# A change to a kernel

A Trainium2 kernel in Tile for eight cores. Each change is traced through the code before it is run; then its result is given, and at the end why.

## The inputs

From the reference program:

~~~python
D_MODEL = 1024
BATCH = 1
SEQ = 512
DEPTH = 2
MIX_WIDTH = D_MODEL
ATTN_HEADS = 8
ATTN_HEAD_DIM = 64
ATTN_DIM = ATTN_HEADS * ATTN_HEAD_DIM
CONV_DIM = D_MODEL // 4
CONV_WIDTH = 3
POOL_WINDOWS = (2, 4, 8, 16)
N_POOL_GROUPS = len(POOL_WINDOWS)
POOL_DIM = D_MODEL // 4
POOL_GD = POOL_DIM // N_POOL_GROUPS
D_FF = 2816
Q_BLOCK = 128
RMS_EPS = 1e-6
SPLIT_SIZES = (ATTN_DIM, ATTN_DIM, ATTN_DIM, CONV_DIM, CONV_DIM, CONV_DIM, POOL_DIM)
IN_PROJ_WIDTH = sum(SPLIT_SIZES)
SPLIT_POINTS = tuple(int(v) for v in np.cumsum(SPLIT_SIZES)[:-1])
kernel_name = "hybrid_sbattn_shortconv_pool_macaron"
_drawn_inputs = setup_float32
def setup_float32(seed: int = 0) -> dict:
    key = jax.random.key(0)
    ks = jax.random.split(key, 11)
    f32 = jnp.float32
    x = jax.random.normal(ks[0], (BATCH, SEQ, D_MODEL), f32)
    norm_g = 1.0 + 0.05 * jax.random.normal(ks[1], (DEPTH, 6, D_MODEL), f32)
    ffn_w_gate = jax.random.normal(ks[2], (DEPTH, 2, D_MODEL, D_FF), f32) * D_MODEL ** -0.5
    ffn_w_up = jax.random.normal(ks[3], (DEPTH, 2, D_MODEL, D_FF), f32) * D_MODEL ** -0.5
    ffn_w_down = jax.random.normal(ks[4], (DEPTH, 2, D_FF, D_MODEL), f32) * D_FF ** -0.5
    w_in = jax.random.normal(ks[5], (DEPTH, D_MODEL, IN_PROJ_WIDTH), f32) * D_MODEL ** -0.5
    conv_w = jax.random.normal(ks[6], (DEPTH, CONV_WIDTH, CONV_DIM), f32) * CONV_WIDTH ** -0.5
    pool_w = jax.random.normal(ks[7], (DEPTH, N_POOL_GROUPS, POOL_GD, POOL_GD), f32) * POOL_GD ** -0.5
    pool_scale = 1.0 + 0.05 * jax.random.normal(ks[8], (DEPTH, POOL_DIM), f32)
    w_out = jax.random.normal(ks[9], (DEPTH, MIX_WIDTH, D_MODEL), f32) * MIX_WIDTH ** -0.5
    return {"x": x, "norm_g": norm_g, "ffn_w_gate": ffn_w_gate, "ffn_w_up": ffn_w_up,
            "ffn_w_down": ffn_w_down, "w_in": w_in, "conv_w": conv_w, "pool_w": pool_w,
            "pool_scale": pool_scale, "w_out": w_out}
def setup_float32(seed=0):
    import zlib
    import numpy as np
    out = dict(_drawn_inputs(seed))
    spreads = {}
    factors = {}
    for name, (base, spread) in spreads.items():
        noise = np.random.default_rng([zlib.crc32(name.encode()), seed]).standard_normal(out[name].shape)
        drawn = base * np.exp(spread * noise) if base else spread * noise
        out[name] = __import__('jax').numpy.asarray(drawn.astype(out[name].dtype))
    for name, factor in factors.items():
        out[name] = (out[name] * factor).astype(out[name].dtype)
    return out
def setup_inputs():
    return {k: jnp.asarray(v).astype(jnp.bfloat16) for k, v in setup_float32(0).items()}
~~~

## The kernel

This version passes the check below. Parts that the changes do not touch are left out, as marked.

~~~python
import numpy as np
import ml_dtypes
from concourse import mybir
import concourse.bass as bass
BF = mybir.dt.bfloat16
F32 = mybir.dt.float32
AF = mybir.ActivationFunctionType
ALU = mybir.AluOpType
GROUPS = [list(range(8))]
CORES = ("core_a", "core_b", "hbm")
D = 1024
SEQ = 512
EPS = 1e-6
RC = 128
NCH = SEQ // RC
F = RC // 8
FTS = (128, 128, 96)
NEG = -1.0e6
RS = 6.75
# ... lines 20 to 30 left out
def _tables():
# ... lines 32 to 34 left out
    ident = (s == q).astype(np.float32)
    ones = np.full((128, 128), RS / D, np.float32)
    mask = np.where(q < s, 0.0, NEG).astype(np.float32)
    common = np.concatenate([ident, ones, mask], 1).astype(bf)
    eps = np.zeros((128, 2, F), np.float64)
    for j, k2 in enumerate((4.0, 1.0)):
        eps[1:, j] = np.float64(bf(8 * k2 * EPS))
        eps[0, j] = D * k2 * EPS - eps[1:, j].sum(0)
    common = np.concatenate([common, eps.reshape(128, 2 * F).astype(bf)], 1)
    bands = []
    for w in (2, 4, 8, 16):
        inside = ((s <= q) & (s > q - w)).astype(np.float32)
        first = inside / np.minimum(q + 1, w) - ident
        diag = inside / w - ident
        prev = ((s - 128) > q - w).astype(np.float32) / w
        bands.append(np.stack([first, diag, prev], 1))
# ... lines 51 to 98 stand in the diff
        self.eng, self.cost, self.deps, self.fn = eng, cost, deps, fn
        self.alloc, self.free, self.ready = alloc, free, ready
        self.users, self.left, self.prio, self.done, self.inst, self.gate = [], 0, 0.0, None, None, None
class Plan:
    SAME = {"PE": 0, "ACT": 130, "DVE": 127, "POOL": 130}
    LAG = {"PE": 197, "ACT": 200, "DVE": 180, "AG": 0, "RS": 0, "LD": 0, "POOL": 200, "OUT": 0, "LD0": 0}
    def __init__(self, rings):
        self.ops, self.rings, self.rank = [], rings, 0
    def add(self, eng, cost, deps, fn, alloc=None, free=None, ready=0):
        deps = [d for d in deps if d is not None]
        op = Op(eng, cost, deps, fn, alloc, free, ready)
        for d in deps:
            d.users.append(op)
        op.marks = getattr(fn, '__name__', '') in ('sig', 'vcopy', 'ev', 'sq0', 'keep', 'atcopy')
        op.left, op.rank = len(deps), self.rank
        self.ops.append(op)
        return op
    def order(self):
        for op in reversed(self.ops):
            lat = {"AG": 1900, "RS": 3200}.get(op.eng, op.cost + 150)
            op.prio = lat + max([u.prio for u in op.users], default=0.0)
# ... lines 120 to 126 stand in the diff
            if op.free is not None:
                frees.setdefault(op.free, []).append(op)
        avail = [op for op in self.ops if op.left == 0]
        out = []
        while avail:
            can, sends = [], 1e12
            for op in [max(avail, key=lambda o: o.score)] if ORDER else avail:
                unit = {"AG": "POOL", "RS": "POOL", "LD": "DMA", "LD0": "DMA"}.get(op.eng, op.eng)
                t = op.ready
                for d in op.deps:
                    t = max(t, d.done + (self.SAME if d.eng == op.eng else self.LAG)[d.eng])
                if op.alloc:
                    tag = op.alloc[0]
# ... lines 140 to 157 left out
            t0 = min(t for t, _ in can)
            t, op = max(((t, op) for t, op in can if t <= t0 + (40 if op.eng in ("PE", "DVE", "ACT") else 0)),
                        key=lambda z: z[1].score)
# ... lines 161 to 195 left out
def act(n):
    return 51 + 0.835 * n
def dve(n):
    return 69 + 1.04 * n
def mm(k, n=128):
    return k * n * 0.516
def kernel(tc, ins, outs):
    nc = tc.nc
    out = outs[0]
    pid = nc.partition_id()
# ... lines 206 to 209 left out
    def name(s):
        uid[0] += 1
        return f"{s}_{uid[0]}"
# ... lines 213 to 217 left out
    with tc.sbuf_pool(name="wts", bufs=1) as wp, tc.sbuf_pool(name="acts", bufs=2) as ap, \
# ... lines 219 to 223 left out
        ident, ones, maskneg = (common[:, j * 128:(j + 1) * 128] for j in range(3))
        epsv = common[:, 384:384 + 2 * F].rearrange("p (a f) -> p a f", f=F)
        graw = wp.tile([96, 128], BF, name="graw")
        xown = wp.tile([64, D], BF, name="xown")
# ... lines 228 to 230 left out
        def ffn_loads(l, i):
            wg = wp.tile([128, 8, 384], BF, name=f"wg{l}{i}")
            wu = wp.tile([128, 8, 384], BF, name=f"wu{l}{i}")
            wd = wp.tile([128, 3, D], BF, name=f"wd{l}{i}")
            nc.gpsimd.memset(wg[:, :, 352:384], 0.0)
            nc.gpsimd.memset(wu[:, :, 352:384], 0.0)
            W["f", l, i] = (wg, wu, wd)
            r = []
            for w, src in ((wg, ins["ffn_w_gate"]), (wu, ins["ffn_w_up"])):
                v = src[l, i].rearrange("(t p) f -> p t f", p=128)
                for h in range(2):
                    r.append([(w[:, 4 * h:4 * h + 4, 0:352], v[:, 4 * h:4 * h + 4, :])])
            r.append([(wd[:, 0, :], ins["ffn_w_down"][l, i, 0:128, :])])
            r.append([(wd[:, 1, :], ins["ffn_w_down"][l, i, 128:256, :]),
                      (wd[0:96, 2, :], ins["ffn_w_down"][l, i, 256:352, :])])
            return r
        def mix_loads(l):
            win = wp.tile([128, 8, 320], BF, name=f"win{l}")
            wo = wp.tile([128, D], BF, name=f"wo{l}")
            wpo = wp.tile([64, D], BF, name=f"wpo{l}")
            pw = wp.tile([32, 64], BF, name=f"pw{l}")
            psc = wp.tile([64, 1], BF, name=f"psc{l}")
            cwr = wp.tile([128, 3], BF, name=f"cwr{l}")
            W["m", l] = (win, wo, wpo, pw, psc, cwr)
            src = ins["w_in"][l].rearrange("(t p) c -> p t c", p=128)
            r, col = [], 0
            for off, n in ((0, 64), (512, 64), (2048, 32), (1536, 32), (1792, 32), (1024, 64), (2304, 32)):
                r.append([(win[:, :, col:col + n], src[:, :, bass.ds(pid * n + off, n)])])
                col += n
            r.append([(wo[0:64, :], ins["w_out"][l, bass.ds(pid * 64, 64), :]),
                      (wo[96:128, :], ins["w_out"][l, bass.ds(pid * 32 + 512, 32), :])])
            r.append([(wpo[:], ins["w_out"][l, bass.ds((pid // 2) * 64 + 768, 64), :]),
                      (pw[:], ins["pool_w"][l, 0]),
                      (psc[:], ins["pool_scale"][l].rearrange("(d o) -> d o", o=1)),
                      (cwr[64:96, :], ins["conv_w"][l, :, bass.ds(pid * 32, 32)].rearrange("k c -> c k"))])
            return r
        def load(piece, gate=None):
            for o, i_ in piece:
                after(nc.sync.dma_start(out=o, in_=i_), gate)
# ... lines 270 to 282 stand in the diff
            Pst[c] = ap.tile([128, RC * (c + 1) + 1], F32, tag=f"P{c}", bufs=1, name=f"P{c}")
            nc.gpsimd.memset(Pst[c][:, RC * (c + 1):RC * (c + 1) + 1], 1.0)
        ub = {}
        for c in range(NCH):
            ub[c] = wp.tile([128, RC + 2], BF, name=f"u{c}")
        nc.gpsimd.memset(ub[0][64:96, 0:2], 0.0)
        def bank(tag, dt=F32):
            return pp.tile([128, 512 if dt == F32 else 1024], dt, tag=tag, bufs=RINGS[tag], name=name(tag))
        RINGS = {"T": 6, "st": 1}
        plan = Plan(RINGS)
        add = plan.add
        I32 = mybir.dt.int32
        def rsq(y, mp, w, v, dep, free=None, cost=None):
            n = cost or dve(F)
            d = add("DVE", n, [dep], lambda: nc.vector.tensor_scalar(
                y().bitcast(I32), mp().bitcast(I32), -0.5, RMAGIC, ALU.mult, ALU.add))
            d = add("DVE", n, [d], lambda: nc.vector.tensor_tensor(w(), y(), y(), op=ALU.mult))
            d = add("DVE", n, [d], lambda: nc.vector.tensor_tensor(w(), w(), mp(), op=ALU.mult))
            d = add("DVE", n, [d], lambda: nc.vector.scalar_tensor_tensor(v(), w(), RB, w(), ALU.add, ALU.mult))
            return add("DVE", n, [d], lambda: nc.vector.scalar_tensor_tensor(y(), v(), RD, y(), ALU.add, ALU.mult), free=free)
        g = wp.tile([128, 12, 8], F32, name="g")
# ... lines 304 to 313 stand in the diff
        ms = [msall[:, c * F:(c + 1) * F] for c in range(NCH)]
        xready, msready = {}, {}
        loaded = {}
        def gather(c, hn, ft):
            def ag():
                nxt = ap.tile([128, 8, 8 * F], BF, tag=f"hT{c}", name=name("hT"))
                with tc.collective(replica_groups=GROUPS, shared_outs=[nxt[:]], sems=1, stream=f"c{c}") as cc:
                    (recv,) = cc.sems
                    inc = cc.remote_dma_broadcast_einops(nxt[:], hn()[:], remote_sem=recv, repeat="R p e -> S p R e")
                    cc.wait_inc(recv, inc, acquire=[nxt[:]])
                hT[c] = (nxt, ft)
            return ag
        def first_norm():
            tmp = {}
            def tr():
                tmp["xp"] = bank("T", BF)[:, 0:512].rearrange("p (t c f) -> p t c f", c=NCH, f=F)
                for t in range(8):
# ... lines 331 to 372 stand in the diff
            pscf = wp.tile([64, 1], F32, name=f"pscf{l}")
            cw = wp.tile([128, 3], F32, name=f"cw{l}")
            dg = wp.tile([128, 3, 32], BF, name=f"dg{l}")
            pwT = wp.tile([64, 32], BF, name=f"pwTs{l}")
            tmp = {}
            def tr():
                tmp["t"] = t = bank("T", BF)
                nc.tensor.transpose(t[0:64, 0:32], pw[:], ident[0:32, 0:32])
            def fold(h):
                def fn():
                    tmp[h] = u = bank("T")
                    nc.tensor.matmul(u[64:96, :], pwT[:], wpo[:, h * 512:(h + 1) * 512], start=True, stop=True)
                return fn
            d0 = add("DVE", 70, fed, lambda: nc.vector.tensor_copy(pscf[:], psc[:]), ready=at)
            d1 = add("DVE", 70, fed, lambda: nc.vector.tensor_copy(cw[64:96, :], cwr[64:96, :]), ready=at)
            ds = [add("DVE", 80, [d1], (lambda j: lambda: nc.vector.tensor_scalar(
                dg[64:96, j, :], ident[64:96, 64:96], cw[64:96, j:j + 1], None, ALU.mult))(j)) for j in range(3)]
            t = add("PE", 60, fed, tr, alloc=("T", f"pwT{l}"), ready=at)
            t = add("DVE", 100, [t, d0], lambda: nc.vector.tensor_scalar(
                pwT[:], tmp["t"][0:64, 0:32], pscf[:], None, ALU.mult), free=("T", f"pwT{l}"))
            es = []
            for h in range(2):
                m = add("PE", 260, [t], fold(h), alloc=("T", f"wpf{l}{h}"))
                es.append(add("ACT", act(512), [m], (lambda h: lambda: nc.scalar.copy(
# ... lines 397 to 403 stand in the diff
        def bc_t(a):
            return a.unsqueeze(1).to_broadcast([128, 8, F])
        def bc_g(n):
            return g[:, n, :].unsqueeze(2).to_broadcast([128, 8, F])
        def project_out(key, c, at, parts, deps):
            tmp, ends = {}, []
            wide = 2 if key == ("f", 1, 1, NCH - 1) else 4
            for t0 in range(0, 8, wide):
                def dn(t0=t0):
                    if "src" not in tmp:
                        tmp["src"] = ap.tile([128, 8, 8, F], BF, tag=f"src{c}", bufs=1, name=name("src"))
                    tmp[t0] = ps = bank("T")[:, 0:wide * RC].rearrange("p (t r) -> p t r", r=RC)
                    ws = parts()
                    for j in range(wide):
                        for k, (w, r) in enumerate(ws):
                            nc.tensor.matmul(ps[:, j, :], w[:, (t0 + j) * 128:(t0 + j + 1) * 128], r,
                                             start=(k == 0), stop=(k == len(ws) - 1))
                def ev(t0=t0):
                    o = tmp["src"][:, :, t0:t0 + wide, :].rearrange("p r t f -> p t r f")
                    return nc.scalar.copy(o, tmp[t0].rearrange("p t (r f) -> p t r f", f=F))
                d = add("PE", mm(wide * (3 if key[0] == "f" else 1)), deps, dn, alloc=("T", (key, t0)), ready=at)
                ends.append(add("ACT", act(wide * RC), [d], ev, free=("T", (key, t0))))
            return tmp, ends
        sigmoids = []
        def ffn(l, i, c):
            key = ("f", l, i, c)
# ... lines 430 to 436 stand in the diff
                        t["g"] = bank("T")[:, 0:3 * RC].rearrange("p (a r) -> p a r", r=RC)
                    for k in range(8):
                        nc.tensor.matmul(v3(t["g"][:, ft, :]), wg[:, k, ft * 128:ft * 128 + 128], hk(c, k),
                                         start=(k == 0), stop=(k == 7))
                return fn
            def up(ft):
                def fn():
                    if ft != 1:
                        t["u", ft] = bank("T")
                    u = t["u", ft // 2 * 2][:, ft % 2 * RC:(ft % 2 + 1) * RC]
                    for k in range(8):
                        nc.tensor.matmul(v3(u), wu[:, k, ft * 128:ft * 128 + 128], hk(c, k),
                                         start=(k == 0), stop=(k == 7))
                return fn
# ... lines 451 to 455 left out
            def mul(a, b):
                def fn():
                    if a == 0:
                        t["h"] = ap.tile([128, 3, RC], BF, tag=f"h{c}", bufs=1, name=name("h"))
                    u = t["u", a][:, 0:(b - a) * RC].rearrange("p (a r) -> p a r", r=RC)
                    nc.vector.tensor_tensor(t["h"][:, a:b], t["sg"][:, a:b], u, op=ALU.mult)
                return fn
            d = arrive[c]
            for ft in range(3):
                d = [add("PE", mm(8), d + lw[0:8], gate(ft), alloc=("T", (key, "g")) if ft == 0 else None, ready=late)]
            s = add("ACT", act(384), d, sig)
            sigmoids.append(s)
            s = add("DVE", dve(384), [s], silu, free=("T", (key, "g")))
# ... lines 469 to 479 stand in the diff
            win, wo, dg, dg_ops, wo_ops = prep[l]
            t = {}
            n = RC * (c + 1)
            if c == 0:
                keys[l] = wp.tile([64, SEQ], BF, tag="kT", name=name("kT"))
            kt = keys[l]
            vt = wp.tile([128, 96], BF, tag=f"vp{c}", name=name("vp"))
            def qk():
                t["qk"] = ps = bank("T")[:, 0:RC]
                for k in range(8):
                    nc.tensor.matmul(v3(ps), win[:, k, 0:128], hk(c, k), start=(k == 0), stop=(k == 7))
            def qcopy():
                t["q"] = ap.tile([64, RC], BF, tag=f"qT{c}", bufs=1, name=name("qT"))
# ... lines 493 to 589 left out
        def exchange(closed, key, c, gpost, gpre, coef, ft):
            srct, src_ops = closed
            t = {}
            xr, m2 = xres[c], ms[c]
# ... lines 594 to 612 left out
            def reduce():
                ps = bank("T")
# ... lines 615 to 617 left out
            def sq0():
                t["pr"] = ap.tile([128, 3, 8, F], BF, tag=f"pr{c}", bufs=1, name=name("pr"))
                return nc.scalar.activation(t["pr"][:, 0], t["red"], AF.Square, scale=1.0 / coef)
# ... lines 621 to 627 left out
            def stat():
                t["st"] = bank("st")[:, 0:3 * F].rearrange("p (j f) -> p j f", f=F)
                t["sm"] = ap.tile([128, 8, F], F32, tag=f"sm{c}", bufs=1, name=name("sm"))
                for k in range(8):
                    nc.tensor.matmul(t["st"][:, 0:nst, :], ones, t["pr"][:, 0:nst, k, :], start=(k == 0), stop=False)
                nc.tensor.matmul(t["st"][:, 0, :], ones, epsv[:, 0 if coef == 0.5 else 1, :], start=False, stop=True)
# ... lines 634 to 636 left out
            def m1():
                return t["st"][:, 0, :]
            st = ("st", (key, "st"))
# ... lines 640 to 655 left out
            def new_hn():
                t["hn"] = ap.tile([128, 8 * F], BF, tag=f"hn{c}", bufs=1, name=name("hn"))
# ... lines 658 to 665 left out
            o_s = add("DVE", dve(128), [o_r1], lambda: nc.vector.tensor_tensor(
                t["fg"][:], t["fg"][:], bc_t(r1()), op=ALU.mult))
            if gpre is None:
                o_hn = add("DVE", dve(128), [o_s, xready[c]], lambda: nc.vector.tensor_tensor(
                    new_hn(), xr[:], t["fg"][:], op=ALU.add))
                def turn():
                    t["tp"] = bank("T", BF)[:, 0:128]
                    nc.tensor.transpose(t["tp"], t["hn"][:], ident)
                def turned():
                    t["hn"] = ap.tile([128, 128], BF, tag=f"hr{c}", bufs=1, name=name("hr"))
# ... lines 676 to 678 left out
            else:
                o_a = add("DVE", 169, [o_st], lambda: nc.vector.reciprocal(a2(), m1()))
                o_a = add("DVE", n, [o_a, o_st], lambda: nc.vector.scalar_tensor_tensor(
                    a2(), t["st"][:, 2, :], RS, a2(), ALU.mult, ALU.mult))
                o_a = add("DVE", n, [o_a, msready[c]], lambda: nc.vector.tensor_tensor(a2(), a2(), m2[:], op=ALU.add))
                o_w = add("DVE", n, [o_r1, o_st], lambda: nc.vector.scalar_tensor_tensor(
                    w2(), t["st"][:, 1, :], 2.0, r1(), ALU.mult, ALU.mult), free=st)
                o_w = add("DVE", n, [o_w, o_a], lambda: nc.vector.tensor_tensor(m2[:], a2(), w2(), op=ALU.add))
                msready[c] = o_w
                o_r2 = rsq(r2, lambda: m2[:], w2, v2, o_w)
                o_x = add("DVE", dve(128), [o_s, xready[c]], lambda: nc.vector.tensor_tensor(xr[:], xr[:], t["fg"][:], op=ALU.add))
                xready[c] = o_x
                o_xg = add("DVE", dve(128), [o_x], lambda: nc.vector.tensor_tensor(t["fg"][:], xr[:], bc_g(gpre), op=ALU.mult))
                o_hn = add("DVE", dve(128), [o_xg, o_r2], lambda: nc.vector.tensor_tensor(
                    new_hn(), t["fg"][:], bc_t(r2()), op=ALU.mult))
            arrive[c] = [add("AG", 60, [o_hn], gather(c, lambda: t["hn"], ft))]
# ... lines 695 to 710 stand in the diff
                elif key[0] == "f":
                    small += [(370, [(o[:, q:q + 512], i_[:, q:q + 512])]) for o, i_ in p for q in (0, 512)]
                elif j < 7:
                    o, i_ = p[0]
                    small += [(370 if o.shape[2] == 64 else 230, [(o[:, q:q + 4, :], i_[:, q:q + 4, :])]) for q in (0, 4)]
                else:
                    small += [(370, [q]) for q in (p[:2] if j == 7 else p[:1])]
            if key[0] == "m":
                small.append((100, pieces[-1][1:]))
# ... lines 720 to 728 stand in the diff
        plan.rank = 0
        for l in range(2):
            for c in range(NCH):
                plan.rank += 1
                exchange(ffn(l, 0, c), (l, 0, c), c, l * 6 + 1, l * 6 + 2, 0.5, False)
            plan.rank += 1
            mix_prep(l, 0, loaded["m", l][14:])
            for c in range(NCH):
                plan.rank += 1
                exchange(mixer(l, c), (l, 1, c), c, l * 6 + 3, l * 6 + 4, 1.0, False)
            for c in range(NCH):
                plan.rank += 1
# ... lines 741 to 744 left out
        junk = wp.tile([128, 512], BF, name="junk")
# ... lines 746 to 763 left out
~~~

## The check

Each version is built for the chip and then run in the instruction-level simulator with its race detector on. The run must end, and the outputs must be finite and agree with the reference within bounds. A version can fail by a data race, a semaphore race, a deadlock, NaN or inf, wrong values, a read of memory that it has not written, or a refusal by the build. The simulator fills memory that was never written with NaN and refuses most reads of bytes that still belong to an earlier tile. Tile gives a tile its slot at its first write; tiles of one tag take their slots in the order in which the code first writes them, while other ready work may be reordered; a deadlock over slots is found when the kernel is built.

## Change 1, to the kernel above

~~~diff
--- before.py
+++ after.py
@@ -51,48 +51,48 @@
     bands = np.stack(bands, 0).repeat(2, 0).astype(bf)
     return common, bands
 ORDER = [int(i) for i in """
-2 3 15 5 4 0 16 6 1 7 11 12 17 8 24 9 23 10 18 13 19 14 20 21 22 25 29 27 140 30 141 142 32 34 145 143 31 146 33 144
-36 147 148 35 260 149 28 261 262 150 263 26 152 264 151 48 220 54 153 37 45 180 154 181 182 185 183 186 184 187 188 41
-221 44 156 155 39 189 222 55 158 157 46 192 49 223 40 50 42 190 224 38 193 47 51 225 191 43 52 159 226 194 160 166 161
-227 167 162 228 168 265 163 229 164 266 165 169 176 230 170 177 171 268 53 232 172 195 196 62 231 173 68 198 174 67
-197 267 175 233 63 178 199 269 179 234 200 206 270 201 207 202 300 208 203 301 204 272 302 303 271 209 205 210 304 216
-311 211 273 217 212 319 213 312 214 313 274 215 315 320 218 314 321 236 235 305 316 322 323 325 306 238 237 317 307
-326 324 318 239 327 308 331 309 246 240 328 332 310 247 241 248 329 242 219 276 275 243 330 244 277 278 333 249 245
-279 334 250 256 61 337 251 64 286 365 252 56 257 338 253 59 287 373 280 254 60 367 288 281 255 366 58 282 258 335 374
-368 283 336 284 259 375 369 289 285 379 290 377 376 339 296 370 291 380 381 371 372 419 297 292 378 385 293 420 382
-423 421 294 386 295 383 298 422 424 384 425 427 433 299 341 387 340 434 435 388 342 426 391 74 428 343 439 436 69 473
-392 70 429 66 440 437 430 72 475 344 474 389 438 71 345 65 476 351 390 346 57 352 441 347 353 75 348 481 486 349 393
-354 442 350 477 487 488 482 431 478 479 361 480 489 492 362 493 490 355 76 483 356 395 394 77 484 491 357 432 73 358
-397 445 396 359 91 485 494 85 360 446 398 363 87 443 495 405 399 364 496 406 444 400 407 498 401 497 402 447 403 408
-499 404 409 415 526 410 500 416 411 527 412 413 528 414 417 531 529 532 530 448 533 449 534 450 451 535 452 536 453
-459 502 501 418 460 454 538 504 503 461 537 455 456 457 82 462 539 458 80 505 463 94 566 469 506 512 540 507 567 464
-513 508 465 514 509 568 466 470 510 467 511 571 569 515 468 522 516 572 471 517 523 573 570 518 542 472 541 519 574
-543 520 544 521 575 545 81 524 578 546 552 525 547 553 548 606 554 549 579 550 555 607 551 90 556 562 86 608 557 84
-563 558 99 576 559 609 560 83 561 88 564 611 610 577 565 612 580 613 614 646 615 647 618 616 97 619 582 79 581 648 78
-583 584 95 617 651 98 649 620 585 652 650 592 653 586 654 686 587 593 655 588 594 687 589 590 595 658 591 93 596 602
-96 621 622 688 597 92 603 623 624 89 659 598 656 109 599 689 111 600 106 601 625 107 604 657 690 605 626 632 660 627
-633 691 628 634 629 630 692 635 631 636 693 642 637 694 726 638 643 695 727 639 640 641 696 105 644 661 662 645 663
-664 698 697 665 104 699 728 112 666 672 110 667 731 673 700 668 729 674 669 732 670 730 733 675 671 734 766 682 735
-767 683 676 736 677 116 678 679 701 115 702 680 738 704 102 703 737 681 108 684 117 705 685 739 768 706 712 707 771
-713 740 708 769 714 709 710 772 711 715 773 770 716 722 806 717 774 807 718 723 719 808 775 101 720 721 113 742 741
-776 100 724 809 744 743 725 778 810 777 745 103 779 811 114 746 752 747 812 753 780 748 754 749 750 813 814 751 861
-815 762 857 755 763 862 847 846 816 756 848 850 859 757 849 858 758 126 759 818 760 131 817 782 761 129 764 781 123
-860 819 784 865 765 783 863 871 851 820 864 785 852 872 873 866 853 786 792 877 787 855 854 874 793 788 867 878 789
-856 794 875 868 790 869 795 911 876 791 796 870 879 797 802 919 912 798 130 880 803 913 124 799 821 883 822 133 800
-920 881 824 823 118 884 801 914 921 125 825 804 882 922 923 805 826 832 915 925 827 924 885 833 926 828 927 916 917
-834 829 965 918 928 830 973 835 831 967 836 966 842 969 837 974 843 838 931 975 970 929 839 132 932 968 976 840 119
-930 887 971 841 127 886 977 844 979 122 933 889 888 978 934 981 845 972 890 980 937 985 891 938 935 897 892 128 982
-936 121 1019 893 138 898 986 894 899 983 939 895 1021 896 1023 1020 984 900 907 901 1022 908 1024 902 987 903 1032
-1027 904 905 988 906 1033 1025 1034 991 989 1028 1026 120 992 137 1038 941 940 136 909 1039 942 1029 990 943 910 1030
-1035 944 993 1031 945 1036 951 946 952 947 1037 953 1072 948 949 950 1073 954 961 955 1040 962 956 1074 957 1041 958
-134 1042 959 1075 960 1077 139 995 994 963 1043 1076 1078 964 996 997 1044 1080 998 1045 1079 999 135 1005 1000 1006
-1100 1046 1001 1081 1002 1007 1101 1003 1008 1004 1102 1009 1015 1010 1105 1016 1011 1103 1012 1082 1013 1104 1014
-1106 1017 1047 1083 1048 1018 1084 1050 1049 1108 1051 1085 1107 1052 1058 1053 1128 1059 1086 1054 1109 1060 1055
-1129 1056 1061 1057 1110 1062 1068 1063 1069 1064 1130 1111 1065 1066 1112 1067 1131 1070 1088 1087 1071 1133 1132
-1113 1089 1134 1114 1090 1091 1135 1092 1136 1157 1093 1094 1137 1158 1095 1096 1138 1097 1159 1115 1116 1098 1139
-1162 1099 1160 1163 1180 1161 1164 1165 1188 1117 1140 1166 1118 1119 1167 1120 1121 1141 1173 1122 1168 1123 1171
-1142 1174 1124 1169 1172 1125 1170 1126 1175 1143 1144 1145 1146 1176 1127 1147 1148 1149 1177 1150 1151 1178 1179
-1152 1189 1181 1153 1182 1154 1183 1155 1184 1185 1186 1156 1187 1190 1191
+3 2 4 5 6 7 0 8 1 9 10 11 12 13 19 21 14 15 20 22 17 24 18 23 25 26 16 27 34 143 28 31 40 29 144 41 37 30 42 32 145 38
+35 33 148 146 149 147 150 36 151 183 152 184 155 39 153 156 49 47 223 48 154 53 55 185 157 188 186 189 187 190 191 224
+192 225 44 195 51 158 159 46 226 161 54 160 193 227 58 196 45 57 50 162 194 56 228 169 43 163 229 170 164 197 171 165
+166 230 167 231 263 168 232 179 264 172 304 180 173 233 303 306 174 307 305 175 52 176 235 177 73 198 199 234 65 178
+201 67 181 200 265 236 182 202 266 268 237 209 203 210 269 204 267 314 211 205 271 206 270 207 316 315 212 208 318 213
+272 214 317 219 275 319 215 71 220 328 61 216 238 239 329 59 217 330 240 273 62 276 218 63 241 331 64 221 242 274 332
+222 322 243 249 333 244 250 277 245 308 320 251 246 323 309 321 247 324 312 248 336 334 325 313 252 368 259 253 260
+335 337 326 254 369 255 310 370 256 327 376 257 311 258 371 75 261 377 372 279 278 382 378 262 281 280 338 383 384 340
+373 339 282 379 374 385 380 341 66 283 80 289 422 375 381 284 342 290 388 285 291 424 386 286 423 287 426 389 387 292
+288 293 425 299 427 294 390 300 436 428 295 430 296 391 429 297 438 437 392 72 431 394 393 79 442 298 344 70 343 301
+443 439 395 302 346 345 440 432 396 347 433 441 434 348 354 349 435 444 355 476 350 445 356 351 352 448 353 478 446
+477 357 364 449 480 358 365 359 447 479 60 360 78 361 397 398 484 481 450 362 489 400 363 482 366 483 491 490 495 399
+496 485 401 486 492 487 402 488 493 367 451 403 452 404 408 494 454 405 409 453 406 410 497 68 411 407 69 455 412 418
+498 74 529 413 419 83 462 77 499 456 414 463 530 457 85 415 500 464 458 76 416 459 501 417 460 82 420 531 461 502 465
+534 421 472 466 532 473 503 535 467 468 533 536 469 537 569 470 538 471 570 474 541 539 505 504 475 542 507 506 571
+540 81 574 572 543 575 573 508 576 577 509 515 609 510 516 511 578 610 512 517 513 518 579 514 87 519 525 93 544 520
+89 545 581 521 86 526 580 522 91 547 523 546 90 611 524 88 582 527 548 612 528 614 583 555 549 556 615 550 613 616 557
+551 617 649 552 618 553 650 558 554 559 565 619 560 566 561 95 562 621 563 94 584 585 620 84 564 587 92 567 586 651
+622 568 588 652 654 623 595 589 596 655 590 653 656 597 591 657 689 592 658 593 690 598 594 599 605 659 600 606 96 601
+97 625 624 661 602 101 627 626 603 660 98 604 628 607 102 662 691 629 635 630 608 636 663 631 694 692 637 632 633 695
+638 693 696 639 634 640 729 697 641 645 730 642 698 643 646 731 644 647 734 732 665 648 735 664 733 666 736 667 737 99
+668 111 738 769 675 100 669 770 676 670 107 677 671 114 672 771 116 673 112 674 108 774 678 113 685 772 679 117 686
+775 773 118 699 104 680 777 103 106 681 120 701 682 110 700 683 105 684 109 687 115 739 702 688 741 703 740 776 742
+809 778 743 810 781 779 705 704 782 707 706 811 780 708 812 814 783 709 715 710 815 813 744 716 711 816 745 712 717
+747 746 713 817 718 714 748 719 818 720 125 749 725 821 119 721 784 785 722 124 726 786 723 122 819 750 755 822 127
+751 724 756 133 752 727 753 757 820 787 728 754 758 765 788 823 759 850 854 766 789 760 795 761 868 790 796 762 791
+797 763 864 792 853 869 764 793 849 767 860 870 865 798 794 871 866 799 862 805 867 800 861 855 768 806 824 880 801
+863 852 851 881 802 858 825 874 872 803 827 826 876 875 856 134 859 828 873 137 877 914 857 829 132 835 804 139 878
+830 918 836 915 807 879 831 916 837 832 808 882 917 833 919 883 838 922 834 928 839 845 886 840 929 846 131 884 930
+923 126 887 920 968 141 924 885 142 931 972 135 921 925 841 970 888 932 969 842 934 843 973 933 971 844 935 847 926
+982 936 927 974 976 937 984 975 983 940 977 938 941 978 988 985 939 980 848 890 889 986 981 989 942 891 979 892 987
+893 1022 894 900 895 901 896 1026 902 897 1023 1024 898 1030 903 899 1027 904 910 1025 905 1031 136 911 1028 990 906
+121 944 1035 907 130 1032 943 129 908 1033 1036 909 123 1037 138 945 1029 128 991 1041 140 994 912 1042 946 992 1038
+995 913 947 993 948 954 1039 949 1034 996 950 955 1040 951 956 1075 952 957 953 1043 958 964 1076 959 965 1044 960
+1045 961 962 1047 1046 963 1077 966 1048 1080 967 998 997 1081 1078 1049 1000 999 1082 1079 1001 1083 1103 1002 1008
+1003 1104 1084 1004 1009 1005 1105 1010 1006 1011 1007 1108 1012 1018 1106 1051 1109 1050 1019 1107 1052 1110 1013
+1053 1087 1014 1111 1015 1112 1016 1054 1017 1088 1113 1020 1061 1055 1021 1062 1056 1063 1085 1057 1114 1058 1059
+1060 1115 1064 1086 1071 1065 1072 1066 1131 1089 1067 1116 1068 1132 1069 1070 1117 1133 1073 1136 1134 1137 1135
+1138 1139 1090 1091 1140 1092 1143 1093 1094 1095 1096 1141 1097 1144 1098 1074 1099 1118 1119 1100 1142 1120 1101
+1121 1122 1123 1160 1145 1124 1125 1161 1126 1127 1162 1102 1128 1165 1163 1166 1129 1183 1164 1167 1130 1191 1168
+1146 1169 1170 1147 1174 1148 1192 1171 1149 1175 1176 1150 1151 1172 1177 1152 1153 1173 1154 1155 1178 1156 1157
+1158 1179 1159 1180 1182 1181 1193 1184 1185 1186 1187 1188 1189 1190 1194
 """.split()]
 class Op:
     def __init__(self, eng, cost, deps, fn, alloc, free, ready):
@@ -120,7 +120,7 @@
         place = {id(self.ops[i]): -j for j, i in enumerate(ORDER)}
         for op in self.ops:
             op.score = place[id(op)] if ORDER else op.prio - 1e6 * op.rank
-        engine = {"PE": 0.0, "ACT": 0.0, "DVE": 0.0, "POOL": 0.0, "DMA": 6000.0, "OUT": 0.0}
+        engine = {"PE": 0.0, "ACT": 0.0, "DVE": 0.0, "POOL": 0.0, "DMA": 8700.0, "OUT": 0.0}
         held = {t: [] for t in self.rings}
         frees = {}
         for op in self.ops:
@@ -270,13 +270,16 @@
         warm = wp.tile([128, 1], F32, name="warm")
         nc.vector.memset(warm[:], 0.0)
         nc.scalar.activation(warm[:], warm[:], AF.Sigmoid)
-        for c in range(NCH):
-            nc.sync.dma_start(out=xown[c * F:(c + 1) * F, :], in_=x[0, bass.ds(pid * F + c * RC, F), :])
+        xin = wp.tile([128, D], BF, name="xin")
+        nc.sync.dma_start(out=xin[:], in_=x[0, 0:RC, :])
         nc.sync.dma_start(out=common[:], in_=common_d[:])
         first = ffn_loads(0, 0)
         load(first[0])
         nc.sync.dma_start(out=graw[:], in_=ins["norm_g"].rearrange("l n (t p) -> (l n t) p", p=128))
-        for piece in first[1:4]:
+        load(first[1])
+        for c in range(NCH):
+            nc.sync.dma_start(out=xown[c * F:(c + 1) * F, :], in_=x[0, bass.ds(pid * F + c * RC, F), :])
+        for piece in first[2:]:
             load(piece)
         Pst = {}
         for c in range(NCH):
@@ -304,10 +307,50 @@
         def gains_t():
             gains_t.ps = gp = bank("T", BF)
             nc.tensor.transpose(gp[:, 0:96], graw[:], ident[0:96, 0:96])
-        gains_ps = add("PE", 100, [], gains_t, alloc=("T", "gains"), ready=4200)
+        gains_ps = add("PE", 100, [], gains_t, alloc=("T", "gains"), ready=4400)
         gains = add("DVE", dve(96), [gains_ps], lambda: nc.vector.tensor_copy(
             g[:].rearrange("p a t -> p (a t)"), gains_t.ps[:, 0:96]), free=("T", "gains"))
         hT, arrive = {}, {}
+        xn = [wp.tile([128, D], BF, name=f"xn{b}") for b in range(1)]
+        ssq = [wp.tile([128, 4], F32, name=f"ssq{b}") for b in range(1)]
+        def chunk_norm(b, at):
+            m, r, w, v = ((lambda j: (lambda: ssq[b][:, j:j + 1]))(j) for j in range(4))
+            junk = {}
+            def sq_a():
+                junk["a"] = ap.tile([128, 512], BF, tag="junka", name=name("ja"))
+                nc.scalar.activation(junk["a"][:], xin[:, 0:512], AF.Square, accum_out=m())
+            def sq_v():
+                junk["v"] = ap.tile([128, 512], BF, tag="junkv", name=name("jv"))
+                nc.vector.tensor_tensor_reduce(junk["v"][:], xin[:, 512:1024], xin[:, 512:1024], 1.0, 0.0,
+                                               ALU.mult, ALU.add, w())
+            da = add("ACT", 620, [], sq_a, ready=at)
+            dv = add("DVE", 610, [], sq_v, ready=at)
+            d = add("DVE", 65, [da, dv], lambda: nc.vector.tensor_tensor(m(), m(), w(), op=ALU.add))
+            d = add("DVE", 65, [d], lambda: nc.vector.tensor_scalar(m(), m(), RS / D, RS * EPS, ALU.mult, ALU.add))
+            d = rsq(r, m, w, v, d)
+            halves = []
+            for h in range(2):
+                halves.append(add("DVE", 230, [d], (lambda h: lambda: nc.vector.tensor_scalar(
+                    xn[b][:, h * 512:(h + 1) * 512], xin[:, h * 512:(h + 1) * 512], r(), None, ALU.mult))(h)))
+            hT[b] = (ap.tile([128, 8, RC], BF, tag=f"hT{b}", name=f"hTi{b}"), None)
+            o_ = hT[b][0]
+            ends = []
+            for t0, t1, eng in ((0, 4, "DVE"), (4, 7, "ACT"), (7, 8, "DVE")):
+                tp = {}
+                def tr(t0=t0, t1=t1, tp=tp):
+                    tp[0] = bank("T", BF)[:, 0:(t1 - t0) * 128].rearrange("p (j q) -> p j q", q=128)
+                    for t in range(t0, t1):
+                        nc.tensor.transpose(tp[0][:, t - t0, :], xn[b][:, t * 128:(t + 1) * 128], ident)
+                tag = ("T", f"fn{b}{t0}")
+                d = add("PE", 90 * (t1 - t0), halves[:1 if t1 <= 4 else 2], tr, alloc=tag)
+                if eng == "DVE":
+                    ends.append(add("DVE", dve(128 * (t1 - t0)), [d, gains], (lambda t0, t1, tp: lambda: nc.vector.tensor_tensor(
+                        o_[:, t0:t1, :], tp[0], g[:, 0, t0:t1].unsqueeze(2).to_broadcast([128, t1 - t0, 128]), op=ALU.mult))(t0, t1, tp), free=tag))
+                else:
+                    for t in range(t0, t1):
+                        ends.append(add("ACT", 251, [d, gains], (lambda t, t0, tp: lambda: nc.scalar.mul(
+                            o_[:, t, :], tp[0][:, t - t0, :], g[:, 0, t:t + 1]))(t, t0, tp), free=tag))
+            arrive[b] = ends
         xall = wp.tile([128, NCH, 8, F], F32, name="xall")
         xres = [xall[:, c] for c in range(NCH)]
         msall = wp.tile([128, NCH * F], F32, name="msall")
@@ -331,42 +374,38 @@
                     nc.tensor.transpose(tmp["xp"][:, t].rearrange("p c f -> p (c f)"),
                                         xown[:, t * 128:(t + 1) * 128], ident[0:64, 0:64])
             tag = ("T", "xp")
-            d_tr = add("PE", 500, [], tr, alloc=tag, ready=2900)
-            for c0, c1 in ((0, 1), (1, NCH)):
-                m = c1 - c0
-                sq = wp.tile([128, 8, m, F], BF, name=f"xsq{c0}")
-                xg = wp.tile([128, m, 8, F], F32, name=f"xg{c0}")
-                rw = wp.tile([128, 4, m * F], F32, name=f"xr{c0}")
-                st = ("st", f"x{c0}")
-                def sq0(c0=c0, c1=c1, sq=sq):
-                    return nc.scalar.activation(sq[:], tmp["xp"][:, :, c0:c1], AF.Square)
-                def xcopy(c0=c0, c1=c1):
-                    return nc.scalar.copy(xall[:, c0:c1].rearrange("p c t f -> p t c f"), tmp["xp"][:, :, c0:c1])
-                def stat(c0=c0, m=m, sq=sq):
-                    tmp[c0] = ps = bank("st")[:, 0:m * F]
-                    for t in range(8):
-                        nc.tensor.matmul(ps, ones, sq[:, t].rearrange("p c f -> p (c f)"), start=(t == 0), stop=False)
-                    nc.tensor.matmul(ps.rearrange("p (c f) -> p c f", f=F), ones,
-                                     epsv[:, 1, :].unsqueeze(1).to_broadcast([128, m, F]), start=False, stop=True)
-                d_sq = add("ACT", act(128 * m), [d_tr], sq0, free=tag)
-                d_x = add("ACT", act(128 * m), [d_tr, d_sq], xcopy, free=tag)
-                d_st = add("PE", 260, [d_sq], stat, alloc=st)
-                n = dve(m * F)
-                y, w, v = ((lambda j, rw=rw: (lambda: rw[:, j]))(j) for j in range(3))
-                d = rsq(y, lambda c0=c0: tmp[c0], w, v, d_st, cost=n)
-                d_ms = add("DVE", n, [d_st], (lambda c0, c1: lambda: nc.vector.tensor_copy(
-                    msall[:, c0 * F:c1 * F], tmp[c0]))(c0, c1), free=st)
-                d_g = add("DVE", dve(128 * m), [d_x, gains], (lambda c0, c1, m, xg: lambda: nc.vector.tensor_tensor(
-                    xg[:], xall[:, c0:c1], g[:, 0, :].unsqueeze(1).unsqueeze(3).to_broadcast([128, m, 8, F]),
-                    op=ALU.mult))(c0, c1, m, xg))
-                for c in range(c0, c1):
-                    hn = wp.tile([128, 8 * F], BF, name=f"xh{c}")
-                    d_h = add("DVE", dve(128), [d, d_g], (lambda c, c0, hn, xg, rw: lambda: nc.vector.tensor_tensor(
-                        hn[:].rearrange("p (t f) -> p t f", t=8), xg[:, c - c0],
-                        rw[:, 0, (c - c0) * F:(c - c0 + 1) * F].unsqueeze(1).to_broadcast([128, 8, F]),
-                        op=ALU.mult))(c, c0, hn, xg, rw))
-                    xready[c], msready[c] = d_x, d_ms
-                    arrive[c] = [add("AG", 60, [d_h], gather(c, lambda hn=hn: hn, False))]
+            st = ("st", "x")
+            sq = wp.tile([128, 8, NCH * F], BF, name="xsq")
+            xg = wp.tile([128, NCH, 8, F], F32, name="xg")
+            rw = wp.tile([128, 3, NCH * F], F32, name="xr")
+            def sq0():
+                return nc.scalar.activation(sq[:], tmp["xp"].rearrange("p t c f -> p t (c f)"), AF.Square)
+            def xcopy():
+                return nc.scalar.copy(xall[:].rearrange("p c t f -> p t c f"), tmp["xp"])
+            def stat():
+                tmp["st"] = ps = bank("st")[:, 0:NCH * F]
+                for t in range(8):
+                    nc.tensor.matmul(ps, ones, sq[:, t], start=(t == 0), stop=False)
+                nc.tensor.matmul(ps.rearrange("p (c f) -> p c f", f=F), ones,
+                                 epsv[:, 1, :].unsqueeze(1).to_broadcast([128, NCH, F]), start=False, stop=True)
+            d_tr = add("PE", 500, [], tr, alloc=tag, ready=5800)
+            d_sq = add("ACT", act(512), [d_tr], sq0, free=tag)
+            d_x = add("ACT", act(512), [d_tr, d_sq], xcopy, free=tag)
+            d_st = add("PE", 260, [d_sq], stat, alloc=st)
+            y, w, v = ((lambda j: (lambda: rw[:, j]))(j) for j in range(3))
+            d = rsq(y, lambda: tmp["st"], w, v, d_st, cost=dve(64))
+            d_ms = add("DVE", dve(64), [d_st, d], lambda: nc.vector.tensor_copy(msall[:], tmp["st"]), free=st)
+            xready[0], msready[0] = d_x, d_ms
+            for c in range(1, NCH):
+                hn = wp.tile([128, 8 * F], BF, name=f"xh{c}")
+                d_g = add("DVE", dve(128), [d_x, gains], (lambda c: lambda: nc.vector.tensor_tensor(
+                    xg[:, c], xall[:, c], g[:, 0, :].unsqueeze(2).to_broadcast([128, 8, F]), op=ALU.mult))(c))
+                d_h = add("DVE", dve(128), [d, d_g], (lambda c, hn: lambda: nc.vector.tensor_tensor(
+                    hn[:].rearrange("p (t f) -> p t f", t=8), xg[:, c],
+                    rw[:, 0, c * F:(c + 1) * F].unsqueeze(1).to_broadcast([128, 8, F]), op=ALU.mult))(c, hn))
+                xready[c], msready[c] = d_x, d_ms
+                plan.rank = c + 1
+                arrive[c] = [add("AG", 60, [d_h], gather(c, lambda hn=hn: hn, False))]
         prep = {}
         def mix_prep(l, at, fed):
             win, wo, wpo, pw, psc, cwr = W["m", l]
@@ -397,7 +436,9 @@
                     wo[64:96, h * 512:(h + 1) * 512], tmp[h][64:96, :]))(h), free=("T", f"wpf{l}{h}")))
             prep[l] = (win, wo, dg, ds, es)
         def hk(c, k):
-            a = hT[c][0]
+            a, ft = hT[c]
+            if ft is None:
+                return a[:, k, :].rearrange("p (r f) -> p r f", f=F)
             return a[:].rearrange("p r (t f) -> p t r f", t=8)[:, k]
         def v3(a):
             return a.rearrange("p (r f) -> p r f", f=F)
@@ -430,7 +471,7 @@
             wg, wu, wd = W["f", l, i]
             t = {}
             late = 5600 if (l, i) == (0, 0) else 0
-            lw = [None] * 16 * (late > 0) + loaded["f", l, i]
+            lw = loaded.get(("f", l, i), [])
             def gate(ft):
                 def fn():
                     if ft == 0:
@@ -469,11 +510,11 @@
             us = []
             d = arrive[c] + d + lw[8:16]
             for ft in range(3):
-                d = [add("PE", mm(8), d, up(ft), alloc=("T", (key, f"u{ft}")) if ft != 1 else None, ready=late and 7500)]
+                d = [add("PE", mm(8), d, up(ft), alloc=("T", (key, f"u{ft}")) if ft != 1 else None, ready=late and 8000)]
                 us += d
             m0 = add("DVE", dve(256), [s, us[1]], mul(0, 2), free=("T", (key, "u0")))
             m1 = add("DVE", dve(128), [m0, us[2]], mul(2, 3), free=("T", (key, "u2")))
-            return project_out(key, c, 0, lambda: [(wd[0:m, k, :], t["h"][0:m, k, :]) for k, m in enumerate(FTS)], [m0, m1] + lw[16:])
+            return project_out(key, c, late and 10200, lambda: [(wd[0:m, k, :], t["h"][0:m, k, :]) for k, m in enumerate(FTS)], [m0, m1] + lw[16:])
         keys = {}
         def mixer(l, c):
             key = ("m", l, c)
@@ -695,16 +736,16 @@
         def final(c):
             add("OUT", 0, arrive[c], lambda: nc.sync.dma_start(
                 out=out[0, c * RC:(c + 1) * RC, :].rearrange("(r f) (t q) -> (f t) r q", f=F, q=128), in_=hT[c][0][:]))
+        plan.rank = 1
+        chunk_norm(0, 2850)
         first_norm()
         at, spacing = 9000, 300
-        for plan.rank, key, pieces in ((0.5, ("f", 0, 0), first), (1.5, ("m", 0), mix_loads(0)), (5.5, ("f", 0, 1), ffn_loads(0, 1)),
+        for plan.rank, key, pieces in ((1.5, ("m", 0), mix_loads(0)), (5.5, ("f", 0, 1), ffn_loads(0, 1)),
                                        (9.5, ("f", 1, 0), ffn_loads(1, 0)), (13.5, ("m", 1), mix_loads(1)),
                                        (18.5, ("f", 1, 1), ffn_loads(1, 1))):
             loaded[key] = []
             small = []
             for j, p in enumerate(pieces):
-                if key == ("f", 0, 0) and j < 4:
-                    continue
                 if key[0] == "f" and j < 4:
                     o, i_ = p[0]
                     small += [(270, [(o[:, q:q + 1, :], i_[:, q:q + 1, :])]) for q in range(4)]
@@ -720,9 +761,6 @@
             if key == ("m", 0):
                 small.append((280, [(band[:], bands_d[bass.ds(pid, 1)].rearrange("o p k q -> p (o k) q"))]))
             for cost, p in small:
-                if plan.rank < 1:
-                    loaded[key].append(add("LD0", cost, arrive[1][0].deps, (lambda p: lambda: load(p, arrive[1][0].deps[0].inst))(p)))
-                    continue
                 loaded[key].append(add("LD", cost, [], (lambda p: lambda gate: load(p, gate))(p), ready=at))
                 at += spacing
         plan.rank = 0
~~~

### Trace

1. The hunks, in diff order.
   - `ORDER`: a new list ending at 1194 (the old one reached 1191).
   - `Plan.order`: the modelled DMA start becomes 8700.
   - Loads: new `xin` [128,1024] BF takes chunk 0's rows. The `xown` loads move later, and all of `first` is loaded ungated.
   - `gains_ps` gets ready 4400. New `chunk_norm` uses `xn0`, `ssq0`, tags `junka`, `junkv` and `hT0`, and T banks `fn00`, `fn04`, `fn07`.
   - `first_norm`: the two column groups become one of 64 columns, and chunk 0 has no gather.
   - `hk`: a branch for `ft is None`.
   - `ffn`: `lw` falls back to `[]`, and ready times change.
   - Tail: `chunk_norm(0, 2850)` is called, and the `LD0` ops are gone.

2. Does `ORDER` fit the new op count? A short list would break `place[id(op)]`.
   - `chunk_norm` adds 4 + 5 (`rsq`) + 2 halves + 2 + 4 + 2 = 19.
   - `first_norm` adds 4 + 5 + 1 + 3×3 = 19. New total: 38.
   - The old one had 1 + 2×10 + 4×2 = 29, plus `LD0` ops for pieces 4 and 5, 2 + 4 = 6. Old total: 35.
   - The difference is +3, and 1192 + 3 = 1195 matches indices 0..1194.
   - Numbering: gains 0–1, `chunk_norm` 2–20, `first_norm` 21–39. Loads are 19+22+22+18+22 = 103, so 40–142, and 143 is the first gate. `... 16 27 34 143` places 143 after 14, 16, 17, 18 and 20, as `arrive[0]` demands.

3. T slots over the opening order `0 8 1 ... 13 19 21 14 15 20 22 17 24 18 23 25 26 16 27 34 143`.
   - Gains is taken and freed by 1. Ops 13, 19, 21 hold three banks; 14 frees `fn00`; 15 takes `fn04`; 20 frees `fn07`.
   - Ops 22 and 23 end `xp`, and 17, 18, 16 end `fn04`. The peak is three held of six before 143.
   - `st` (one slot) is taken at 24. Its last reader is 30, which depends on both 24 and 29 and comes before the first exchange's stat. No slot cycle shows here.

4. `xin`: written by `nc.sync.dma_start(out=xin[:], in_=x[0, 0:RC, :])`, 128 rows × 1024, all bytes. Readers are `sq_a` (0:512), `sq_v` (512:1024) and both halves. Tile tracks the load as a RAW dependency, so `ready=2850` affects only the modelled schedule.

5. `ssq0` columns: m=0, r=1, w=2, v=3.
   - `sq_a` writes m through `accum_out`, and `sq_v` writes w. The add folds w into m, then `tensor_scalar(m, m, RS/D, RS*EPS)` finishes it.
   - Does `rsq` overwrite w too early? Its first w write is `w()=y*y`, in a later op that depends on the add through `d`. Closed.
   - r is written by the magic step before `y*y` reads it, and v before its use.
   - Is the scale that of the old path? There, `ones` = RS/D times squares plus eps rows whose sum is D·EPS gives RS·(mean+EPS), the same quantity.

6. Operand legality.
   - `accum_out` goes to fp32, and the junk outputs are SBUF bf16, written only. `Square` is a plain table function; the Trainium skill's ScalarE page lists it among the activation functions and describes an accumulator output.
   - `tensor_tensor_reduce` is called positionally, with `1.0, 0.0, ALU.mult, ALU.add, w()`. Its signature is not printed and the Trainium skill does not say it; a wrong order would be refused at build. This stays as residual risk.
   - `nc.scalar.mul` with `g[:, 0, t:t + 1]` is a [128,1] scale operand, which ACTIVATE accepts.
   - The multiply by gains reads one PSUM tensor (`tp[0]`) and one SBUF tensor, within the limit of one PSUM tensor input that the Trainium skill's PSUM page gives.

7. Transposes: `xn0[:, t*128:(t+1)*128]` bf16 into bf16 PSUM, 128 columns each, at 256-byte steps.
   - Group (0,4) reads columns 0..511, and `halves[:1]` covers those. Group (4,7) reads 512..895 and (7,8) 896..1023, each waiting on both halves.
   - Do ACT and DVE meet in one bank? DVE reads `fn00` and `fn07`, ACT reads `fn04`: separate tiles, hence separate banks.
   - Do PE writes overlap ACT reads of `fn04`? All three transposes are issued in op 15 before ops 16–18, and Tile orders same-bank accesses across engines.

8. Layout of `hT[0]`: `o_[:, t, q]` holds feature t·128+p of row q.
   - `hk` splits q as r·16+f. A gathered tile gives `p t r f`[:,k], where rank r owns rows r·16..r·16+15, as in `pid * F + c * RC`. Both have shape [128,8,16] in the same row order.
   - All eight t are written (0–3 DVE, 4–6 ACT, 7 DVE) before `gate` reads them.
   - Gains: `g[:, 0, t0:t1]` has the index the old path used. `gains` is in the dependencies of all five ends.

9. Tag `hT0`: `hTi0` is 2048 bytes per partition, as is a gather tile, with two default buffers.
   - The first write is op 14, so it takes slot one. Chunk 0's first gather takes slot two, and the second gather needs the `ffn(0,0,0)` readers finished.
   - Can a peer write too soon? The collective declares `shared_outs=[nxt[:]]`, and Tile issues ready signals that peers wait for. Every core runs the same order, so addresses agree.
   - Chunk 0's first gather now follows its first exchange, and `stream="c0"` merely has one use fewer.

10. `first_norm`: `xp` is [128,8,4,16] and `sq` [128,8,64] is written whole.
    - The matmuls for t=0, 1, ..., 7 read `sq[:, t]`, with start only at t=0. The eps matmul on [128,4,16] closes the group in one `st` bank.
    - `msall[:]` gets all 64 columns, and `ms[0]` is its first 16.
    - `xg[:, 0]` stays unwritten, yet readers use c=1..3 only. `rw` has indices 0..2 and all are used.
    - `xall` is filled for all chunks, so `xready[0]` covers chunk 0's residual.
    - Lambdas bind c and `hn` by argument; `tmp` is read at emission.

11. Removed `LD0` loads: does `wd` for (0,0) still arrive before use? `for piece in first[2:]: load(piece)` covers pieces 2 to 5, and pieces 0 and 1 are loaded above. `lw` is `[]`, so its slices are empty lists; Tile's tracking orders DMA before matmul. Row block `wd[0:96, 2, :]` matches `FTS` 96. The lost gate on `arrive[1][0].deps` only delayed those loads; no other writer touches `wd00`.

12. Space: `xin` 2048 + `xn0` 2048 + junk 4096 + a small `ssq0`, less `xh0` and some of `rw`: about 8 KiB more. Printed weights are about 74 KB for the FFNs and 19 KB for the mixers, and the printed activations are some tens of KB, well below 208 KiB. The full total cannot be formed because tiles are left out.

13. Precision: `xn0` is rounded to bf16 before the gain multiply, one extra rounding on chunk 0 only, small beside the bf16 chain that follows.

14. No fault follows from the printed lines. The riskiest new access is `gate` reading `hTi0` through `hk`; `arrive[b] = ends` and the `ft is None` branch close it. What remains is the positional call in step 6 and the omitted scheduling lines. The forecast is that the version should pass.

Verdict before the run: it passes the check (chance of passing: 84 in 100).

### Result

The version passed the check.

## Why change 1 passed

A near version read memory that it had not written, or went out of bounds:

~~~text
concourse.bass_interp.WorkerFailure: Worker process crashed during simulation: 1 (exit code 1), 2 (exit code 1), 3 (exit code 1), 4 (exit code 1), 5 (exit code 1), 6 (exit code 1), 7 (exit code 1), 8 (exit code 1)
Worker 1 raised ValueError: xown_114: access pattern [[16384, 4], [1, 16384]] at element offset 0, with 2-byte elements, spans bytes [0, 32768) of each partition, counted from the tensor's first byte there, but the tensor's bytes there are [0, 2048). On trn2 a run past the end does not wrap into the next partition: it lands on whatever is allocated after the tensor in the same one. Keep the access inside the tensor, or allocate one tensor that covers the whole range
[cut]
~~~

From that version to this one:

~~~diff
--- before.py
+++ after.py
@@ -278,6 +278,6 @@
         nc.sync.dma_start(out=graw[:], in_=ins["norm_g"].rearrange("l n (t p) -> (l n t) p", p=128))
         load(first[1])
-        nc.sync.dma_start(out=xown[:].rearrange("(c f) d -> c f d", f=F),
-                          in_=x[0].rearrange("(c r) d -> c r d", r=RC)[:, bass.ds(pid * F, F), :])
+        for c in range(NCH):
+            nc.sync.dma_start(out=xown[c * F:(c + 1) * F, :], in_=x[0, bass.ds(pid * F + c * RC, F), :])
         for piece in first[2:]:
             load(piece)
~~~

The near version broke at the load of `xown`, a [64, 1024] bf16 tile that the change moves behind `load(first[1])`. Its 64 partitions hold four chunks of 16 rows, so the load has to reach partitions 0, 16, 32 and 48 in turn.

The passing line does this with four DMAs: `xown[c * F:(c + 1) * F, :]`. Each is a plain slice of 16 partitions with 1024 elements (2048 bytes) in each, exactly the tensor's row. Only the DRAM side carries the offset `pid * F + c * RC`.

The near version used one DMA into `xown[:].rearrange("(c f) d -> c f d", f=F)`. The message shows the pattern as `[[16384, 4], [1, 16384]]`: four entries in dim 0, 16 rows apart, each followed by 16384 contiguous elements. That is 32768 bytes in a partition where the tensor has 2048. The rows meant for the next 15 partitions would run on inside the first.

The deciding rule is in the Trainium skill's DMA page: partitions come from dim 0 alone, and a run past the row's end lands on whatever follows in the same partition. The message states the second half, and the two agree. The page adds that such a DMA builds and runs on trn2 with data misplaced; the near version on a chip: not run.

The trace in hindsight. The forecast was right. One clause does not hold: step 6 says that a wrong order in the positional call would be refused at build. No printed line supports that, and an exchange of `1.0` with `0.0` keeps the argument types and could as well build and give wrong values. The counts hold on recount: 19 + 19 new operations against 29 + 6 old ones, 103 loads, index 143 for the first gate, three T slots at the peak, and about 7.5 KiB more space.

The outcome rests on steps 2 to 11 together. Yet the place where the near version broke was only named, in step 1 ("The `xown` loads move later"). No step checked the destination's partitions or row length.

The pass settles for the build and simulator the positional call left open in step 6, and the total that step 12 could not form because tiles are left out. Step 9's point on peers leaned on how Tile signals readiness, which no printed line shows.

To carry over. When a change moves or merges DMA loads into an SBUF tile, write out the SBUF-side pattern and check that only dim 0 steps partitions and that the later dims stay within the tensor's bytes in one partition.
